# A change to a kernel

A Trainium2 kernel in raw Bass. Each change is traced through the code before it is run; then its result is given, and at the end why.

## The inputs

From the reference program:

~~~python
D_MODEL = 1024
BATCH = 1
SEQ = 1024
DEPTH = 2
DEC_BATCH = 8
DEC_SEQ = 4
PAST_LEN = 4096
PAGE_SIZE = 128
D_HEAD = 64
H_SB = 8
H_DSA = 8
KV_DSA = 2
H_IDX = 8
D_IDX = 64
DSA_TOPK = 256
Q_BLOCK = 128
ROPE_THETA = 10000.0
RK_N = 64
RK_H = D_MODEL // RK_N
RK_DECAY_LORA = 64
RK_AAA_LORA = 64
RK_GATE_LORA = 160
RK_GN_EPS = 64e-5
D_FF = 2816
CONV_W = 3
NORM_EPS = 1e-6
N_ATT_LAYERS = (DEPTH + 1) // 2
N_RWKV_LAYERS = DEPTH // 2
ATT_WIDTH = (H_SB + H_DSA) * D_HEAD
SPLIT_SIZES = (H_SB * D_HEAD, H_SB * D_HEAD, H_SB * D_HEAD,
               H_DSA * D_HEAD, KV_DSA * D_HEAD, KV_DSA * D_HEAD,
               H_IDX * D_IDX, D_IDX, H_IDX)
SPLIT_POINTS = [int(s) for s in np.cumsum(SPLIT_SIZES)[:-1]]
ATT_IN = int(sum(SPLIT_SIZES))
kernel_name = 'sb_dsa_rwkv7_convffn_step'
~~~

The reference program's inputs, by name, type and shape:

~~~text
x_prompt: float32 [1, 1024, 1024]
x_sample: float32 [8, 4, 1024]
cache_sb_k: float32 [1, 320, 128, 8, 64]
cache_sb_v: float32 [1, 320, 128, 8, 64]
cache_dsa_k: float32 [1, 320, 128, 2, 64]
cache_dsa_v: float32 [1, 320, 128, 2, 64]
cache_idx_k: float32 [1, 320, 128, 64]
page_table: int32 [8, 32]
state_wkv: float32 [1, 8, 16, 64, 64]
state_shift: float32 [1, 8, 1024]
state_ffn_conv: float32 [2, 8, 2, 5632]
norm_mix_pre: float32 [2, 1024]
norm_mix_post: float32 [2, 1024]
norm_ffn_pre: float32 [2, 1024]
norm_ffn_post: float32 [2, 1024]
att_w_in: float32 [1, 1024, 2888]
att_w_out: float32 [1, 1024, 1024]
rk_mix: float32 [1, 6, 1024]
rk_w_r: float32 [1, 1024, 1024]
rk_w_k: float32 [1, 1024, 1024]
rk_w_v: float32 [1, 1024, 1024]
rk_w_o: float32 [1, 1024, 1024]
rk_w0: float32 [1, 1024]
rk_w1: float32 [1, 1024, 64]
rk_w2: float32 [1, 64, 1024]
rk_a0: float32 [1, 1024]
rk_a1: float32 [1, 1024, 64]
rk_a2: float32 [1, 64, 1024]
rk_g1: float32 [1, 1024, 160]
rk_g2: float32 [1, 160, 1024]
rk_k_k: float32 [1, 1024]
rk_k_a: float32 [1, 1024]
rk_r_k: float32 [1, 16, 64]
rk_ln_w: float32 [1, 1024]
rk_ln_b: float32 [1, 1024]
ffn_w_up: float32 [2, 1024, 5632]
ffn_conv_w: float32 [2, 3, 5632]
ffn_conv_b: float32 [2, 5632]
ffn_w_down: float32 [2, 2816, 1024]
~~~

## The kernel

This version passes the check below. Parts that the changes do not touch are left out, as marked.

~~~python
from contextlib import ExitStack
import concourse.bass as bass
from concourse import mybir
F32 = mybir.dt.float32
BF16 = mybir.dt.bfloat16
I32 = mybir.dt.int32
ACT = mybir.ActivationFunctionType
ALU = mybir.AluOpType
AX = mybir.AxisListType
P = 128
D = 1024
KD = D // P
SEQ = 1024
NT = SEQ // P
NB, NQ = 8, 4
NS = NB * NQ
T = SEQ + NS
NCH = 3
CW = T // NCH
PAST = 4096
PAGE = 128
NPG = PAST // PAGE
DH = 64
HP = 4
# ... lines 25 to 28 left out
TOPK = 256
LOW = -3e38
OFF_KA, OFF_VA, OFF_QB, OFF_KB, OFF_VB, OFF_QI, OFF_KI, OFF_WI = 512, 1024, 1536, 2048, 2176, 2304, 2816, 2880
class Link:
    def __init__(self, eng, sem):
        self.eng, self.sem, self.base, self.n, self.start = eng, sem, 0, 0, 0
    def __call__(self, ins):
        ins.then_inc(self.sem, 1)
        self.n += 1
        self.eng.wait_ge(self.sem, self.base + self.n)
    def enter(self, i, per):
        self.start = self.base + self.n
        self.base, self.n = i * per + self.start, 0
    def leave(self, times, per):
        assert self.n == per, (self.n, per)
        self.base, self.n = self.start + times * per, 0
class Stage:
# ... lines 46 to 50 left out
    def sb(self, name, shape, dt=F32):
        return self.ctx.enter_context(self.nc.sbuf_tensor(f"{self.name}_{name}", shape, dt))
    def ps(self, name, shape, dt=F32):
        return self.ctx.enter_context(self.nc.psum_tensor(f"{self.name}_{name}", shape, dt))
    def sem(self, name):
        s = self.nc.alloc_semaphore(f"{self.name}_{name}")
        self.sems.append(s)
        return s
    def block(self):
        return self.ctx.enter_context(self.nc.Block())
# ... lines 61 to 72 left out
        made = s.sem("made")
        block = s.block()
# ... lines 75 to 100 left out
        tp = [s.ps(f"tp{i}", [P, KD, P]) for i in range(2)]
        loaded, turned, copied, saved = s.sem("loaded"), s.sem("turned"), s.sem("copied"), s.sem("saved")
        block = s.block()
# ... lines 104 to 126 left out
def stage_norm(nc, K, name, src, gain, dst, residual=None, square=None):
# ... lines 128 to 133 left out
        loaded, squared_a, squared_v, summed, rooted, inverted, scaled, added = (s.sem(x) for x in (
            "loaded", "squared_a", "squared_v", "summed", "rooted", "inverted", "scaled", "added"))
        block = s.block()
# ... lines 137 to 185 left out
        cos, sin, half = (free[:, i, :] for i in range(3))
        acc = [s.ps(f"acc{u}", [P, NCH, 512]) for u in range(2)]
        w_loaded = [s.sem(f"w_loaded{u}") for u in range(2)]
        tables, product, taken, steps = s.sem("tables"), s.sem("product"), s.sem("taken"), s.sem("steps")
        block = s.block()
# ... lines 191 to 282 left out
        row = [s.sb(f"row{i}", [P, 3, 512]) for i in range(2)]
        tp = [s.ps(f"tp{i}", [P, 3, 512]) for i in range(2)]
        turned, taken, stored, stepped = s.sem("turned"), s.sem("taken"), [s.sem(f"stored{i}") for i in range(2)], s.sem("stepped")
        block = s.block()
# ... lines 287 to 334 left out
CHOOSING = [qt for qt in range(NT) if (qt + 1) * P > TOPK]
CHOSEN_EARLY = CHOOSING
def index_scores(A, qt):
    at = sum((t + 1) * P for t in CHOOSING if t < qt)
# ... lines 339 to 345 left out
        block = s.block()
# ... lines 347 to 382 left out
def stage_stick_prompt(nc, K, A, oT):
    steps = [(qc, lt, par) for qc in range(2) for lt in range(qc * 4 + 3, -1, -1) for par in range(2)]
# ... lines 385 to 388 left out
        qc, lt, _ = steps[j]
        return max(lt - qc * 4, 0) * P
    B = 4
    with Stage(nc, "stick") as s:
        kst, qst = s.sb("kst", [P, SEQ]), s.sb("qst", [P, SEQ])
        capped, expd, sp_, wgt = (s.sb(x, [P, B, 512]) for x in ("capped", "expd", "softplus", "weight"))
        later = s.sb("later", [P, 2, B, 512])
        o_sb = s.sb("o_sb", [P, 512])
        best, passed = s.sb("best", [P, 8]), s.sem("passed")
# ... lines 398 to 404 left out
        block = s.block()
# ... lines 406 to 417 left out
                def scores(j):
                    qc, lt, par = steps[j]
                    c = col0(j)
                    pe.wait_ge(w_ready, n * i + j + 1)
                    h = slice(par * DH, par * DH + DH)
                    pe.matmul(z[j % B][:, c:512], kst[h, lt * P:(lt + 1) * P], qst[h, qc * 512 + c:qc * 512 + 512],
                              start=True, stop=False, skip_group_check=True).then_inc(z_ready, 1)
# ... lines 425 to 434 left out
                def output(j):
                    qc, lt, par = steps[j]
                    if j == first[qc]:
                        pe.wait_ge(o_copied, 2 * i + qc + 1)
                        pe.matmul(o[qc][:, :], K.zeros16[:, 0:P], K.zeros16[:, :], start=True, stop=False,
                                  skip_group_check=True)
                    if j in diag:
                        pe.wait_ge(w_masked, len(diag) * i + diag.index(j) + 1)
                    else:
                        pe.wait_ge(w_ready, n * i + j + 1 + B)
                    for q in range(col0(j) // P, 4):
                        last = pe.matmul(o[qc][:, q * P + par * DH:q * P + par * DH + DH], wgt[:, j % B, q * P:(q + 1) * P],
                                         A.vtok[:, lt, bass.ds(i * P + par * DH, DH)], start=False, stop=False,
                                         skip_group_check=True)
                    last.then_inc(w_used, 1)
# ... lines 450 to 490 left out
        def _(dve):
            dve.sem_inc(o_copied, 2)
            link = Link(dve, chain)
            sums = [j for j in range(n) if steps[j][1] > 0]
            rounds = [qt for _ in range(TOPK // 8 // HP) for qt in CHOSEN_EARLY]
            per = len(diag) + 2 * len(rounds)
            with dve.Fori(0, HP) as i:
                link.enter(i, per)
                for m in range(n + 3):
                    for qt in rounds[len(rounds) * m // (n + 3):len(rounds) * (m + 1) // (n + 3)]:
                        score = index_scores(A, qt)
# ... lines 502 to 523 left out
                    qc, lt, par = steps[j]
                    c = col0(j)
                    dve.wait_ge(ln_r, n * i + j + 1)
                    soft = sp_[:, j % B, c:512]
# ... lines 528 to 532 left out
                    if j in sums:
                        k = j // 2
                        new = later[:, par, (k + 1) % B, :]
# ... lines 536 to 544 left out
def stage_sparse_prompt(nc, K, A, oT):
    units = [(qt, h) for qt in range(NT) for h in range(8)]
    H = len(units)
    with Stage(nc, "sparse") as s:
        bias = s.sb("bias", [P, SEQ])
        best = s.sb("best", [P, 8])
        masked, prob, probT = ([s.sb(f"{x}{i}", [P, SEQ]) for i in range(2)] for x in ("masked", "prob", "probT"))
# ... lines 552 to 555 left out
        turned_ps = s.ps("turned", [P, 1024])
# ... lines 557 to 561 left out
        block = s.block()
# ... lines 563 to 567 left out
        def _(pe):
# ... lines 569 to 585 left out
            def output(j):
                qt, h = units[j]
                pe.wait_ge(p_taken, j + 1)
                if h == 0 and qt > 0:
                    pe.wait_ge(scaled, qt)
                for l in range(qt + 1):
                    last = pe.matmul(o[:, h * DH:(h + 1) * DH], probT[j % 2][:, l * P:(l + 1) * P],
                                     A.vtok[:, l, 512 + (h % 2) * DH:512 + (h % 2) * DH + DH], start=(l == 0), stop=(l == qt))
                last.then_inc(o_ready, 1)
                if h == 7:
                    pe.wait_ge(scaled, qt + 1)
                    if qt > 0:
                        pe.wait_ge(o_taken, qt)
                    for r in range(HP):
                        last = pe.transpose(oTp[:, r * P:(r + 1) * P], o_sb[:, r * P:(r + 1) * P], K.ident[:, :])
                    last.then_inc(o_turned, 1)
            for j in range(H):
# ... lines 603 to 605 left out
                if j >= 2:
                    output(j - 2)
            turn(H - 1)
            output(H - 2)
            output(H - 1)
        @block.scalar
        def _(act):
            act.preload_act_table_set("natural_log_exp_and_others")
            def take(j):
# ... lines 615 to 617 left out
                if j >= 2:
                    act.wait_ge(o_ready, j - 1)
                act.activation(probT[j % 2][:, 0:w], turned_ps[:, 0:w], ACT.Copy).then_inc(p_taken, 1)
            def finish(qt):
                act.wait_ge(o_turned, qt + 1)
                act.activation(oT[:, HP:2 * HP, qt * P:(qt + 1) * P], oTp[:, :].rearrange("p (r q) -> p r q", r=HP),
                               ACT.Copy).then_inc(o_taken, 1)
            for j, (qt, h) in enumerate(units):
# ... lines 626 to 629 left out
                act.activation(prob[j % 2][:, 0:w], masked[j % 2][:, 0:w], ACT.Exp, bias=negtop[j % 4][:, 0:1],
                               scale=DH ** -0.5, accum_out=total[qt % 2][:, h:h + 1]).then_inc(expd, 1)
# ... lines 632 to 638 left out
        def _(dve):
            link = Link(dve, chain)
            def normalise(qt):
                dve.wait_ge(expd, 8 * qt + 8)
                link(dve.reciprocal(inv[qt % 2][:, :], total[qt % 2][:, :]))
                dve.wait_ge(o_ready, 8 * qt + 8)
                if qt > 0:
                    dve.wait_ge(o_turned, qt)
                dve.tensor_tensor(o_sb[:, :].rearrange("p (h d) -> p h d", h=8), o[:, :].rearrange("p (h d) -> p h d", h=8),
                                  inv[qt % 2][:, :].unsqueeze(2).to_broadcast([P, 8, DH]), ALU.mult).then_inc(scaled, 1)
            for j, (qt, h) in enumerate(units):
                w = width(qt)
                if h == 0 and qt in CHOOSING:
                    score = index_scores(A, qt)
                    for _ in range(0 if qt in CHOSEN_EARLY else TOPK // 8):
                        link(dve.max(best[:, :], score))
                        link(dve.match_replace(score, best[:, :], score, LOW))
                    link(dve.tensor_scalar(bias[:, 0:w], score, LOW / 2, FILL, ALU.is_gt, ALU.mult))
                    link(dve.tensor_tensor(bias[:, w - P:w], bias[:, w - P:w], K.causal[:, :], ALU.add))
                if h == 0 and width(qt) <= TOPK:
                    link(dve.memset(bias[:, 0:w], 0.0))
                    link(dve.tensor_tensor(bias[:, w - P:w], bias[:, w - P:w], K.causal[:, :], ALU.add))
                dve.wait_ge(product, j + 1)
                if j >= 2:
                    dve.wait_ge(expd, j - 1)
                dve.tensor_tensor_reduce(masked[j % 2][:, 0:w], prod[j % 2][:, 0:w], bias[:, 0:w], 1.0, FILL, ALU.add, ALU.max,
                                         top[j % 4][:, :]).then_inc(masked_r, 1)
                dve.wait_ge(masked_r, j + 1)
                dve.tensor_scalar(negtop[j % 4][:, :], top[j % 4][:, :], -(DH ** -0.5), None, ALU.mult).then_inc(negated, 1)
                if h == 1 and qt > 0:
                    normalise(qt - 1)
            normalise(NT - 1)
def page_numbers(nc, eng, pages, at, n, n_pool):
    _, values = nc.values_load_multi_w_load_instructions(
        pages[0:1, bass.ds(at, n)], engines=[eng.engine], min_val=0, max_val=n_pool - 1,
# ... lines 674 to 901 stand in the diff
    NC = NPG // G
    CH = G * PAGE
    ic = I.cache_idx_k[0]
    n_pool = ic.shape[0]
    NR = 3
    order = [(c, b) for c in range(NC) for b in range(NB)]
    with Stage(nc, "sindex") as s:
        pages = s.sb("pages", [1, NB * NPG], I32)
        score = A.score
        ring = s.sb("ring", [P, NR, G, DH])
        kT = s.sb("kT", [P, 2, CH])
        relu = s.sb("relu", [P, 2, CH])
        qi = s.sb("qi", [DH, NB, 8, NQ])
        wi8, pick8, pick4 = s.sb("wi8", [8, NS]), s.sb("pick8", [8, 8, NQ]), s.sb("pick4", [NQ, 8, NQ])
        wall, same = s.sb("wall", [NS, NS]), A.same
        wsel = s.sb("wsel", [P, 2, NS])
        tp = [s.ps(f"tp{i}", [P, 512]) for i in range(2)]
        prod = [s.ps(f"prod{i}", [P, 512]) for i in range(2)]
        acc = [s.ps(f"acc{i}", [P, 512]) for i in range(2)]
        misc = s.ps("misc", [P, 512])
        (table, built, laid, small, small_taken, steps, turned, copied, product, relued, chunk_done, chunk_taken) = (
            s.sem(x) for x in ("table", "built", "laid", "small", "small_taken", "steps", "turned", "copied", "product",
                               "relued", "chunk_done", "chunk_taken"))
        arrived = [s.sem(f"arrived{i}") for i in range(NR)]
        block = s.block()
        N = len(order)
        @block.sync
        def _(sp):
            sp.dma_start(pages[:, :], I.page_table.rearrange("(o b) n -> o (b n)", o=1)).then_inc(table, 16)
            sp.wait_ge(table, 16)
            def load(n, b, c, cache, width, free):
                if free is not None:
                    sp.wait_ge(*free)
                numbers = page_numbers(nc, sp, pages, b * NPG + c * G, G, n_pool)
                for u in range(G):
                    sp.dma_start(ring[:, n % NR, u, 0:width], cache[bass.ds(numbers[u], 1)].rearrange("o p n -> p (o n)"))\
                      .then_inc(arrived[n % NR], 16)
            for n, (c, b) in enumerate(order):
                load(n, b, c, ic, DH, (turned, n - NR + 1) if n >= NR else None)
        @block.gpsimd
        def _(pool):
            for t in (pick8, pick4):
                pool.memset(t[:], 1.0).then_inc(built, 1)
            pool.memset(wsel[:], 0.0).then_inc(built, 1)
            pool.wait_ge(built, 3)
            for t, pattern, mul in ((pick8, [[-1, 8], [0, NQ]], 1), (pick4, [[0, 8], [-1, NQ]], 1)):
                pool.affine_select(out=t[:], in_=t[:], compare_op=ALU.is_equal, fill=0.0, base=0, pattern=pattern,
                                   channel_multiplier=mul).then_inc(built, 1)
        @block.tensor
        def _(pe):
            pe.wait_ge(built, 5)
            pe.transpose(misc[0:8, 0:NS], A.wtok[0:NS, NT, :], K.ident[0:NS, 0:NS]).then_inc(small, 1)
# ... lines 954 to 960 left out
            pe.wait_ge(laid, 1)
            def turn(n, width):
                pe.wait_ge(arrived[n % NR], 16 * G * (n // NR + 1))
                if n >= 2:
                    pe.wait_ge(copied, n - 1)
                for u in range(G):
                    last = pe.transpose(tp[n % 2][0:width, u * P:(u + 1) * P], ring[:, n % NR, u, 0:width], K.ident[:, :])
                last.then_inc(turned, 1)
            def index_product(n, b, keys, cols):
                if n >= 8 and n % 4 == 0:
                    pe.wait_ge(relued, n // 4 - 1)
                rows = slice(n % 4 * NS, (n % 4 + 1) * NS)
                pe.matmul(prod[n // 4 % 2][rows, 0:cols], qi[:, b, :, :].rearrange("p h q -> p (h q)"), keys,
                          start=True, stop=True).then_inc(product, 1)
            def index_sum(r, cols):
                c, half = r // 2, r % 2
# ... lines 977 to 1041 left out
def stage_sparse_sample(nc, K, A, I, O, oT):
    L = PAST + NQ
    G = 4
    NC = NPG // G
    CH = G * PAGE
    kc = I.cache_dsa_k[0].rearrange("n p g d -> n p (g d)")
    vc = I.cache_dsa_v[0].rearrange("n p g d -> n p (g d)")
    n_pool = kc.shape[0]
    NR = 3
    order = [(c, b) for c in range(NC) for b in range(NB)]
    with Stage(nc, "ssparse") as s:
        pages = s.sb("pages", [1, NB * NPG], I32)
# ... lines 1054 to 1056 left out
        ring = spare[:, 0:NR * G * P].rearrange("p (r u n) -> p r u n", r=NR, u=G)
        kT = s.sb("kT", [P, 2, CH])
        biasc = s.sb("biasc", [NS, 2, CH])
        qd = s.sb("qd", [P, NB, 2, HP, NQ])
        rep = s.sb("rep", [NS, NB, 8, NQ])
        vnew = spare[0:NQ, NR * G * P:(NR * G + NB) * P].rearrange("p (b n) -> p b n", b=NB)
        top, negtop, total, inv = (s.sb(x, [P, 2]) for x in ("top", "negtop", "total", "inv"))
        o_sb = s.sb("o_sb", [P, P])
        tp = [s.ps(f"tp{i}", [P, 512]) for i in range(2)]
# ... lines 1066 to 1072 left out
        arrived = [s.sem(f"arrived{i}") for i in range(NR)]
        block = s.block()
        N = len(order)
        @block.sync
        def _(sp):
# ... lines 1078 to 1080 left out
            def load(n, b, c, cache, width, free):
                if free is not None:
                    sp.wait_ge(*free)
                numbers = page_numbers(nc, sp, pages, b * NPG + c * G, G, n_pool)
                for u in range(G):
                    sp.dma_start(ring[:, n % NR, u, 0:width], cache[bass.ds(numbers[u], 1)].rearrange("o p n -> p (o n)"))\
                      .then_inc(arrived[n % NR], 16)
            for n, (c, b) in enumerate(order):
                load(n, b, c, kc, P, (turned, n - NR + 1) if n >= NR else None)
            for m in range(N):
                hb, c, b4 = m // (NC * 4), m % (NC * 4) // 4, m % 4
# ... lines 1092 to 1094 left out
        def _(pool):
# ... lines 1096 to 1098 left out
            pool.affine_select(out=rep[:], in_=rep[:], compare_op=ALU.is_equal, fill=0.0, base=0,
                               pattern=[[-NQ, NB], [0, 8], [-1, NQ]], channel_multiplier=1).then_inc(built, 1)
# ... lines 1101 to 1275 left out
def stage_linear(nc, K, name, src, kt, loads, n, dst, lead=None):
# ... lines 1277 to 1285 left out
        block = s.block()
# ... lines 1287 to 1326 left out
def attention_out_loads(w):
    W = w[0:HP * P].rearrange("(k p) n -> p k n", p=P)
    S = w[HP * P:].rearrange("(g r d) n -> g d r n", g=2, r=HP)
# ... lines 1330 to 1335 left out
        rows = s.sb("rows", [M, 4, P])
        tp = s.ps("tp", [P, 4, M])
        tq = s.ps("tq", [P, 2, 512])
        loaded, turned, taken = s.sem("loaded"), s.sem("turned"), s.sem("taken")
        block = s.block()
# ... lines 1341 to 1370 left out
        product, evacuated, conved, gelued, steps, zeroed = (s.sem(x) for x in (
            "product", "evacuated", "conved", "gelued", "steps", "zeroed"))
        block = s.block()
# ... lines 1374 to 1438 left out
        tp = [s.ps(f"tp{i}", [18, 4, P]) for i in range(2)]
        turned, taken, stored = s.sem("turned"), s.sem("taken"), s.sem("stored")
        block = s.block()
# ... lines 1442 to 1478 left out
        block = s.block()
# ... lines 1480 to 1485 left out
        rows = s.sb("rows", [P, 2, D])
        tp = [s.ps(f"tp{i}", [P, KD, P]) for i in range(2)]
        turned, taken = s.sem("turned"), s.sem("taken")
        stored = [s.sem(f"stored{i}") for i in range(2)]
        block = s.block()
# ... lines 1491 to 1517 left out
VECTORS = ("mix0", "mix1", "mix2", "mix3", "mix4", "mix5", "w0", "a0", "k_k", "k_a", "r_k", "ln_w", "ln_b")
CHUNK = 64
# ... lines 1520 to 1529 left out
        rows = s.sb("rows", [n_vec * KD, P])
# ... lines 1531 to 1533 left out
        tp = s.ps("tp", [P, n_vec * KD])
        tq = s.ps("tq", [P, KD, NB])
        tr = s.ps("tr", [1 + NB, KD, P])
        loaded, turned, taken, picked, stored = (s.sem(x) for x in ("loaded", "turned", "taken", "picked", "stored"))
        block = s.block()
        src = [I.rk_mix[0][j] for j in range(6)] + [x[0] for x in (I.rk_w0, I.rk_a0, I.rk_k_k, I.rk_k_a)]
# ... lines 1540 to 1572 left out
        block = s.block()
# ... lines 1574 to 1591 left out
        block = s.block()
# ... lines 1593 to 1639 left out
        rows = s.sb("rows", [NS, D])
        tp = s.ps("tp", [NS, KD, P])
        turned, taken, stored = s.sem("turned"), s.sem("taken"), s.sem("stored")
        block = s.block()
# ... lines 1644 to 1664 left out
        squared, summed, rooted, steps, filled = (s.sem(x) for x in ("squared", "summed", "rooted", "steps", "filled"))
        block = s.block()
# ... lines 1667 to 1704 left out
def stage_recurrence(nc, K, S, O, y):
    H = 16
    HG = 4
    with Stage(nc, "scan") as s:
        r, rate, kk, bb, kf, v = (s.sb(x, [P, KD, P]) for x in ("r", "rate", "kk", "bb", "kf", "v"))
        L, before, after, minus = (s.sb(x, [P, KD, P]) for x in ("L", "exp_before", "exp_after", "exp_minus"))
        AR = s.sb("AR", [P, KD, 2, P])
        BF = s.sb("BF", [P, 2, KD, P])
# ... lines 1713 to 1730 left out
        block = s.block()
# ... lines 1732 to 1975 left out
        st = s.sb("state", [P, DH, DH])
# ... lines 1977 to 1983 left out
        loaded, exped, steps, stored, vk_made, out_made = (s.sem(x) for x in (
            "loaded", "exped", "steps", "stored", "vk_made", "out_made"))
        block = s.block()
# ... lines 1987 to 2042 left out
        rows = s.sb("rows", [NS, D])
        tp = s.ps("tp", [P, KD, NS])
        loaded, turned, taken = s.sem("loaded"), s.sem("turned"), s.sem("taken")
        block = s.block()
# ... lines 2047 to 2060 left out
    VR, VW, VB = (VECTORS.index(x) for x in ("r_k", "ln_w", "ln_b"))
# ... lines 2062 to 2067 left out
        steps, product, rooted, filled, used = s.sem("steps"), s.sem("product"), s.sem("rooted"), s.sem("filled"), s.sem("used")
        loaded = [s.sem(f"loaded{i}") for i in range(2)]
        asked = s.sem("asked")
        block = s.block()
# ... lines 2072 to 2127 left out
    S.new = {n: nc.dram_tensor(f"s_{n}_new", (NS, D), F32).ap() for n in ("r", "rate", "kk", "bb", "kf", "v")}
# ... lines 2129 to 2164 left out
    def sb(c, name, shape, dt=F32):
        return c.enter_context(nc.sbuf_tensor(name, shape, dt))
    with ctx:
        K.ones, K.ident = sb(ctx, "ones", [P, P]), sb(ctx, "ident", [P, P])
        K.eps = sb(ctx, "eps", [P, 1])
        K.x_save = nc.dram_tensor("x_save", (P, KD, T), F32).ap()
        oT = sb(ctx, "oT", [P, KD, T])
        with ExitStack() as att:
            K.negones, K.tri, K.before, K.bound, K.causal = (
                sb(att, n, [P, P]) for n in ("negones", "tri", "before", "bound", "causal"))
            K.one = sb(att, "one", [P, 1])
            K.zeros16 = sb(att, "zeros16", [P, 512], BF16)
# ... lines 2177 to 2179 left out
            A.qa, A.ka, A.qb, A.qi = (sb(att, n, [P, HP, T]) for n in ("qa", "ka", "qb", "qi"))
# ... lines 2181 to 2183 left out
            A.vtok = sb(att, "vtok", [P, NT, 640])
# ... lines 2185 to 2191 left out
            with nc.sbuf_tensor("scores", [P, sum((qt + 1) * P for qt in CHOOSING)], F32) as A.scores:
# ... lines 2193 to 2243 left out
    I, O, K = Names(), Names(), Names()
# ... lines 2245 to 2248 left out
     I.rk_r_k, I.rk_ln_w, I.rk_ln_b, I.ffn_w_up, I.ffn_conv_w, I.ffn_conv_b, I.ffn_w_down) = (aps[n] for n in NAMES)
# ... lines 2250 to 2255 left out
~~~

## The check

Each version is built for the chip and then run in the instruction-level simulator with its race detector on. The run must end, and the outputs must be finite and agree with the reference within bounds. A version can fail by a data race, a semaphore race, a deadlock, NaN or inf, wrong values, a read of memory that it has not written, or a refusal by the build. The simulator fills memory that was never written with NaN and refuses most reads of bytes that still belong to an earlier tile.

## Change 1, to the kernel above

~~~diff
--- before.py
+++ after.py
@@ -674,228 +674,291 @@
         skip_runtime_bounds_check_because="the load that the page number addresses has its own check against the cache's end")
     return values
 def stage_stick_sample(nc, K, A, I, O, oT):
-    NP1 = NPG + 1
-    G = 8
-    NG = NPG // G
-    C = 32
+    CP = 2
+    CK = CP * PAGE
+    NC = NPG // CP
+    PP = 4 * CP
+    KR, VR = 12, 8
+    ROWS = 32
     kc = I.cache_sb_k[0].rearrange("n p h d -> n p (h d)")
     vc = I.cache_sb_v[0].rearrange("n p h d -> n p (h d)")
     n_pool = kc.shape[0]
+    steps = []
+    for half in range(2):
+        steps.append((half, None, None))
+        steps += [(half, c, half * NC + NC - 1 - c) for c in range(NC - 1, -1, -1)]
+    paged = [j for j, st in enumerate(steps) if st[1] is not None]
+    n_pages = NB * NPG
     with Stage(nc, "sstick") as s:
-        pages = s.sb("pages", [1, NB * NPG], I32)
-        kring, vring = s.sb("kring", [P, G, 512]), s.sb("vring", [P, G, 512])
-        kT = s.sb("kT", [P, 2, 512])
-        knew, vnew = s.sb("knew", [P, HP, P]), s.sb("vnew", [P, 512])
-        q, qnow = s.sb("q", [P, HP, NB, 8]), s.sb("qnow", [P, HP, 8])
-        new_q = s.sem("new_q")
-        ok, bound = s.sb("ok", [P, C]), s.sb("bound", [P, C])
-        soft, expd, later, wgt = (s.sb(x, [P, NP1 * C]) for x in ("soft", "expd", "later", "wgt"))
-        z = s.ps("z", [P, 3 * 512])
-        tp = [s.ps(f"tp{i}", [P, 512]) for i in range(2)]
-        o, o2 = s.ps("o", [P, 512]), s.ps("o2", [P, 512])
-        osb = s.sb("osb", [C, 512])
+        pages = s.sb("pages", [1, n_pages], I32)
+        kring = s.sb("kring", [P, KR, 512])
+        vring = A.qi[:, :, :].rearrange("p t n -> p (t n)")[:, 0:VR * 512].rearrange("p (r n) -> p r n", r=VR)
+        kT = s.sb("kT", [P, 2, HP, 4, CK])
+        qd = s.sb("qd", [P, 2, HP, 4, ROWS])
+        vnew = s.sb("vnew", [4 * NQ, 2, 512])
+        expd, soft, later, wgt = (s.sb(x, [P, 2, CK]) for x in ("expd", "soft", "later", "wgt"))
+        wT = s.sb("wT", [P, 2, CP, P])
+        osb = A.vtok[:, :, :].rearrange("p t n -> p (t n)")[:, 4608:5120]
+        ok, bound = s.sb("ok", [P, 4 * NQ]), s.sb("bound", [P, 4 * NQ])
+        row, at_row, col, at_col = s.sb("row", [P, 2], I32), s.sb("at_row", [P, 2]), s.sb("col", [P, 2, 4 * NQ], I32), s.sb("at_col", [P, 2, 4 * NQ])
         best, score = s.sb("best", [NS, 8]), A.score[:, 0:PAST + NQ]
-        o_copied, o_turned, passed, pe_passed = (s.sem(x) for x in ("o_copied", "o_turned", "passed", "pe_passed"))
-        (table, made, qmade, v_used, turned, new_k, new_v, z_ready, capped, exp_r, ln_r, sp_ready, masked, later_r,
-         summed, w_ready, w_masked, o_ready, o_taken, steps) = (s.sem(x) for x in (
-             "table", "made", "qmade", "v_used", "turned", "new_k", "new_v", "z_ready", "capped", "exp", "ln",
-             "sp_ready", "masked", "later", "summed", "w_ready", "w_masked", "o_ready", "o_taken", "steps"))
-        scored = s.sem("scored")
-        evac = [s.sem(f"evac{i}") for i in range(2)]
-        k_in = [s.sem(f"k_in{i}") for i in range(G)]
-        v_in = [s.sem(f"v_in{i}") for i in range(G)]
-        block = s.block()
-        banks = [(0, 512), (512, 1024), (1024, NP1 * C)]
+        tp = [s.ps(f"tp{i}", [P, 512]) for i in range(3)]
+        z = [s.ps(f"z{i}", [P, 512]) for i in range(2)]
+        wtp = s.ps("wtp", [P, 512])
+        o = [s.ps(f"o{i}", [P, 512]) for i in range(2)]
+        (table, new_v, numbered, built, laid, turned, kt_ready, scored, capped, exped, lned, softed, masked, summed, x_ready,
+         w_ready, w_bounded, w_turned, wt_ready, valued, o_done, o_copied, o_turned, o_taken, chosen) = (s.sem(x) for x in (
+             "table", "new_v", "numbered", "built", "laid", "turned", "kt_ready", "scored", "capped", "exped", "lned", "softed",
+             "masked", "summed", "x_ready", "w_ready", "w_bounded", "w_turned", "wt_ready", "valued", "o_done", "o_copied",
+             "o_turned", "o_taken", "chosen"))
+        k_in = [s.sem(f"k_in{i}") for i in range(KR)]
+        v_in = [s.sem(f"v_in{i}") for i in range(VR)]
+        block = s.block()
+        def cols(j):
+            return 4 * NQ if steps[j][1] is None else CK
         @block.sync
         def _(sp):
-            sp.dma_start(pages[:, :], I.page_table.rearrange("(o b) n -> o (b n)", o=1)).then_inc(table, 16)
-            sp.wait_ge(table, 16)
-            def load(b, cache, ring, used, arrived):
-                with sp.Fori(0, NG) as g:
-                    numbers = page_numbers(nc, sp, pages, b * NPG + g * G, G, n_pool)
-                    for u in range(G):
-                        sp.wait_ge(used, b * NPG + g * G + u + 1)
-                        sp.dma_start(ring[:, u, :], cache[bass.ds(numbers[u], 1)].rearrange("o p n -> p (o n)"))\
-                            .then_inc(arrived[u], 16)
-            def new_values(b):
-                sp.wait_ge(o_taken, b + 1)
-                sp.dma_start(vnew[0:NQ, :], O.sb_v_s[0][bass.ds(b, 1)].rearrange("o t h d -> (o t) (h d)")).then_inc(new_v, 16)
-            load(0, kc, kring, turned, k_in)
-            with sp.Fori(1, NB) as b:
-                load(b, kc, kring, turned, k_in)
-                load(b - 1, vc, vring, v_used, v_in)
-                sp.wait_ge(made, 7)
-                new_values(b - 1)
-            load(NB - 1, vc, vring, v_used, v_in)
-            new_values(NB - 1)
+            with nc.allow_non_contiguous_dma(reason="1 KiB of page numbers, in the order of the loads"):
+                for b in range(NB):
+                    half, b4 = b // 4, b % 4
+                    dst = pages[0:1, half * 4 * NPG:(half + 1) * 4 * NPG].rearrange("o (m b) -> o m b", b=4)[:, :, b4]
+                    sp.dma_start(dst, I.page_table[b:b + 1, :]).then_inc(table, 16)
+            for half in range(2):
+                sp.dma_start(vnew[:, half, :], O.sb_v_s[0][half * 4:half * 4 + 4].rearrange("b t h d -> (b t) (h d)")).then_inc(new_v, 16)
+            sp.wait_ge(table, 16 * NB)
+            k_numbers, v_numbers = {}, {}
+            def numbers(p):
+                half, c, _ = steps[paged[p]]
+                return page_numbers(nc, sp, pages, half * 4 * NPG + c * PP, PP, n_pool)
+            def load_k(t):
+                if t % PP == 0:
+                    k_numbers[t // PP] = numbers(t // PP)
+                if t >= KR:
+                    sp.wait_ge(turned, t - KR + 1)
+                number = k_numbers[t // PP][t % PP]
+                sp.dma_start(kring[:, t % KR, :], kc[bass.ds(number, 1)].rearrange("o p n -> p (o n)")).then_inc(k_in[t % KR], 16)
+            def load_v(t):
+                if t % PP == 0:
+                    v_numbers[t // PP] = numbers(t // PP)
+                if t >= VR:
+                    sp.wait_ge(valued, t - VR + 1)
+                number = v_numbers[t // PP][t % PP]
+                sp.dma_start(vring[:, t % VR, :], vc[bass.ds(number, 1)].rearrange("o p n -> p (o n)")).then_inc(v_in[t % VR], 16)
+            for t in range(KR):
+                load_k(t)
+            for t in range(n_pages):
+                if t + KR < n_pages:
+                    load_k(t + KR)
+                load_v(t)
         @block.gpsimd
         def _(pool):
-            pool.memset(knew[:, :, :], 0.0).then_inc(made, 1)
-            pool.memset(vnew[:, :], 0.0).then_inc(made, 1)
-            pool.memset(q[:, :, :, :], 0.0).then_inc(made, 1)
-            pool.memset(ok[:, :], 1.0).then_inc(made, 1)
-            pool.memset(bound[:, :], 3e38).then_inc(made, 1)
-            pool.wait_ge(made, 5)
-            for m in (ok, bound):
-                v = m[:, :].rearrange("p (h q) -> p h q", q=NQ)
-                pool.affine_select(out=v, in_=v, compare_op=ALU.is_gt, fill=0.0, base=0, pattern=[[0, 8], [1, NQ]],
-                                   channel_multiplier=-1).then_inc(made, 1)
-            with pool.Fori(0, NB) as b:
-                pool.wait_ge(w_ready, b + 1)
-                pool.wait_ge(qmade, 8)
-                pool.tensor_copy(qnow[:, :, :], q[:, :, bass.ds(b, 1), :].rearrange("p f o n -> p f (o n)")).then_inc(new_q, 1)
-                pool.tensor_copy(knew[:, :, 0:NQ], A.ka[:, :, bass.ds(SEQ + b * NQ, NQ)]).then_inc(new_k, 1)
+            pool.memset(qd[:], 0.0).then_inc(built, 1)
+            pool.iota(row[:, 0:1], [[0, 1]], base=0, channel_multiplier=1).then_inc(built, 1)
+            pool.iota(row[:, 1:2], [[0, 1]], base=0, channel_multiplier=1).then_inc(built, 1)
+            pool.iota(col[:, 0, :].rearrange("p (b t) -> p b t", t=NQ), [[1, 4], [0, NQ]], base=0, channel_multiplier=0).then_inc(built, 1)
+            pool.iota(col[:, 1, :].rearrange("p (b t) -> p b t", t=NQ), [[0, 4], [1, NQ]], base=0, channel_multiplier=0).then_inc(built, 1)
         @block.tensor
         def _(pe):
-            pe.sem_inc(turned, G)
-            pe.sem_inc(v_used, G)
-            pe.sem_inc(scored, 2)
-            pe.wait_ge(qmade, 8)
-            def keys(b):
-                pe.wait_ge(w_ready, b + 1)
-                for c0, c1 in banks:
-                    pe.matmul(z[:, c0:c1], K.zeros16[:, 0:P], K.zeros16[:, 0:c1 - c0], start=True, stop=False,
-                              skip_group_check=True)
-                def score(k, page, f):
-                    at = page * C + f * 8
-                    return pe.matmul(z[:, at:at + 8], k, qnow[:, f, :], start=False, stop=False, skip_group_check=True)
-                pe.wait_ge(new_q, b + 1)
-                for page in range(NPG + 2):
-                    side = page % 2
-                    pe.wait_ge(evac[side], b * (NPG // 2) + page // 2 + 1)
-                    if page < NPG:
-                        pe.wait_ge(k_in[page % G], 16 * (b * NG + page // G + 1))
-                        for f in range(HP):
-                            last = pe.transpose(tp[side][:, f * P:(f + 1) * P], kring[:, page % G, f * P:(f + 1) * P], K.ident[:, :])
-                        last.then_inc(turned, 1)
-                    if page >= 2:
-                        for f in range(HP):
-                            last = score(kT[:, side, f * P:(f + 1) * P], page - 2, f)
-                        last.then_inc(scored, 1)
-                pe.wait_ge(new_k, b + 1)
+            pe.wait_ge(laid, 8)
+            def turn_pages(j):
+                p = paged.index(j)
+                for i in range(PP):
+                    t = p * PP + i
+                    pe.wait_ge(k_in[t % KR], 16 * (t // KR + 1))
+                    if t >= 3:
+                        pe.wait_ge(kt_ready, t - 2)
+                    for f in range(HP):
+                        last = pe.transpose(tp[t % 3][:, f * P:(f + 1) * P], kring[:, t % KR, f * P:(f + 1) * P], K.ident[:, :])
+                    last.then_inc(turned, 1)
+            def scores(j):
+                half, c, _ = steps[j]
+                if c is not None:
+                    pe.wait_ge(kt_ready, PP * (paged.index(j) + 1))
+                if j >= 2:
+                    pe.wait_ge(x_ready, j - 1)
                 for f in range(HP):
-                    last = score(knew[:, f, :], NPG, f)
-                last.then_inc(z_ready, 1)
-            def sums(b):
-                pe.wait_ge(later_r, b + 1)
-                for c0, c1 in banks:
-                    last = pe.matmul(z[:, c0:c1], K.tri[:, :], soft[:, c0:c1], start=False, stop=True, skip_group_check=True)
-                    if c0 < NPG * C:
-                        last = pe.matmul(z[:, c0:c1], K.negones[:, :], later[:, c0 + C:c1 + C], start=False, stop=True,
+                    if c is None:
+                        new = A.ka[:, f, SEQ + half * 4 * NQ:SEQ + (half + 1) * 4 * NQ]
+                        last = pe.matmul(z[j % 2][:, 0:4 * NQ], qd[:, half, f].rearrange("p b r -> p (b r)"), new, start=f == 0, stop=f == HP - 1,
                                          skip_group_check=True)
-                last.then_inc(summed, 1)
-            def values(b):
-                pe.wait_ge(o_taken, b + 1)
-                pe.wait_ge(w_masked, b + 1)
-                for page in range(NPG):
-                    pe.wait_ge(v_in[page % G], 16 * (b * NG + page // G + 1))
-                    pe.matmul(o[0:C, :], wgt[:, page * C:(page + 1) * C], vring[:, page % G, :], start=page == 0, stop=False)\
-                      .then_inc(v_used, 1)
-                pe.wait_ge(new_v, 16 * (b + 1))
-                pe.matmul(o[0:C, :], wgt[:, NPG * C:NP1 * C], vnew[:, :], start=False, stop=True).then_inc(o_ready, 1)
-                pe.wait_ge(o_copied, b + 1)
-                pe.sem_inc(pe_passed, 1)
+                        continue
+                    for b in range(4):
+                        last = pe.matmul(z[j % 2][b * ROWS:(b + 1) * ROWS, 0:CK], qd[:, half, f, b, :],
+                                         kT[:, paged.index(j) % 2, f, b, :], start=f == 0, stop=f == HP - 1, skip_group_check=True)
+                last.then_inc(scored, 1)
+            def turn_weights(j):
+                n = cols(j)
+                if steps[j][1] is None:
+                    pe.wait_ge(w_bounded, steps[j][0] + 1)
+                else:
+                    pe.wait_ge(w_ready, j + 1)
+                if j >= 1:
+                    pe.wait_ge(wt_ready, j)
+                for u in range(0, n, P):
+                    w = min(P, n - u)
+                    last = pe.transpose(wtp[0:w, u:u + P], wgt[:, j % 2, u:u + w], K.ident[:, :])
+                last.then_inc(w_turned, 1)
+            def values(j):
+                half, c, _ = steps[j]
+                pe.wait_ge(wt_ready, j + 1)
+                if c is None:
+                    pe.wait_ge(new_v, 32)
+                    pe.matmul(o[half][:, :], wT[0:4 * NQ, j % 2, 0, :], vnew[:, half, :], start=True, stop=False, skip_group_check=True)
+                    return
+                p = paged.index(j)
+                for u in range(CP):
+                    for b in range(4):
+                        t = p * PP + u * 4 + b
+                        pe.wait_ge(v_in[t % VR], 16 * (t // VR + 1))
+                        last = pe.matmul(o[half][b * ROWS:(b + 1) * ROWS, :], wT[:, j % 2, u, b * ROWS:(b + 1) * ROWS], vring[:, t % VR, :],
+                                         start=False, stop=c == 0 and u == CP - 1, skip_group_check=True)
+                        last.then_inc(valued, 1)
+            def turn_output(half):
+                pe.wait_ge(o_copied, half + 1)
                 for f in range(HP):
-                    last = pe.transpose(o2[:, f * C:(f + 1) * C], osb[:, f * P:(f + 1) * P], K.ident[0:C, 0:C])
+                    last = pe.transpose(o[half][:, f * P:(f + 1) * P], osb[:, f * P:(f + 1) * P], K.ident[:, :])
                 last.then_inc(o_turned, 1)
-            keys(0)
-            sums(0)
-            with pe.Fori(1, NB) as b:
-                keys(b)
-                values(b - 1)
-                sums(b)
-            values(NB - 1)
+            for j in range(len(steps)):
+                if steps[j][1] is not None:
+                    turn_pages(j)
+                if j >= 1:
+                    turn_weights(j - 1)
+                scores(j)
+                if j >= 1:
+                    values(j - 1)
+                if j == NC + 3:
+                    turn_output(0)
+            turn_weights(len(steps) - 1)
+            values(len(steps) - 1)
+            turn_output(1)
         @block.scalar
         def _(act):
             act.preload_act_table_set("natural_log_exp_and_others")
-            act.sem_inc(w_ready, 1)
-            act.sem_inc(evac[0], 1)
-            act.sem_inc(evac[1], 1)
-            def take_keys(b):
-                for page in range(NPG):
-                    side = page % 2
-                    act.wait_ge(turned, b * NPG + page + 1 + G)
-                    act.wait_ge(scored, b * NPG + page + 1)
-                    act.activation(kT[:, side, :], tp[side][:, :], ACT.Copy).then_inc(evac[side], 1)
-            def weights(b):
-                act.wait_ge(summed, b + 1)
-                act.activation(wgt[:, 0:1024], z[:, 0:1024], ACT.Exp)
-                act.activation(wgt[:, 1024:NP1 * C], z[:, 1024:NP1 * C], ACT.Exp).then_inc(w_ready, 1)
-            def softplus(b):
-                act.wait_ge(capped, b + 1)
-                act.activation(expd[:, :], soft[:, :], ACT.Exp).then_inc(exp_r, 1)
-                act.wait_ge(exp_r, b + 1)
-                act.activation(expd[:, :], expd[:, :], ACT.Ln, bias=K.one[:, 0:1]).then_inc(ln_r, 1)
-            take_keys(0)
-            softplus(0)
-            act.wait_ge(summed, 1)
-            weights(0)
-            with act.Fori(1, NB) as b:
-                take_keys(b)
-                softplus(b)
-                weights(b)
+            def take_keys(j):
+                p = paged.index(j)
+                for i in range(PP):
+                    t = p * PP + i
+                    act.wait_ge(turned, t + 1)
+                    if i == 0 and p >= 2:
+                        act.wait_ge(scored, paged[p - 2] + 1)
+                    act.activation(kT[:, p % 2, :, i % 4, (i // 4) * P:(i // 4 + 1) * P], tp[t % 3][:, :].rearrange("p (f n) -> p f n", f=HP),
+                                   ACT.Copy).then_inc(kt_ready, 1)
+            def softplus(j):
+                n = cols(j)
+                act.wait_ge(capped, j + 1)
+                act.activation(expd[:, j % 2, 0:n], expd[:, j % 2, 0:n], ACT.Exp).then_inc(exped, 1)
+                act.wait_ge(exped, j + 1)
+                act.activation(expd[:, j % 2, 0:n], expd[:, j % 2, 0:n], ACT.Ln, bias=K.one[:, 0:1]).then_inc(lned, 1)
+            def weights(j):
+                n = cols(j)
+                act.wait_ge(x_ready, j + 1)
+                act.activation(wgt[:, j % 2, 0:n], wgt[:, j % 2, 0:n], ACT.Exp).then_inc(w_ready, 1)
+            take_keys(paged[0])
+            for j in range(len(steps)):
+                softplus(j)
+                ahead = j + 1 < len(steps) and steps[j + 1][1] is not None and j + 1 != paged[0]
+                if ahead:
+                    p = paged.index(j + 1)
+                    for i in range(PP):
+                        t = p * PP + i
+                        act.wait_ge(turned, t + 1)
+                        if i == 0 and p >= 2:
+                            act.wait_ge(scored, paged[p - 2] + 1)
+                        act.activation(kT[:, p % 2, :, i % 4, (i // 4) * P:(i // 4 + 1) * P],
+                                       tp[t % 3][:, :].rearrange("p (f n) -> p f n", f=HP), ACT.Copy).then_inc(kt_ready, 1)
+                        if i == 3:
+                            weights(j)
+                else:
+                    weights(j)
         @block.vector
         def _(dve):
-            dve.sem_inc(o_taken, 1)
-            link = Link(dve, steps)
-            shifts = (1, 2, 4, 8, 16, 32)
-            ROUNDS = TOPK // 8 // NB
-            PER = len(shifts) + 2 * ROUNDS
-            def choose():
-                for _ in range(ROUNDS):
-                    dve.sem_inc(passed, 1)
-                    link(dve.max(best[:, :], score))
-                    dve.sem_inc(passed, 1)
-                    link(dve.match_replace(score, best[:, :], score, LOW))
-            def chain(b):
-                dve.wait_ge(z_ready, b + 1)
-                dve.tensor_scalar(soft[:, :], z[:, 0:NP1 * C], 40.0, None, ALU.min).then_inc(capped, 1)
-                dve.wait_ge(ln_r, b + 1)
-                link(dve.tensor_tensor(soft[:, :], expd[:, :], z[:, 0:NP1 * C], ALU.max))
-                dve.tensor_tensor(soft[:, NPG * C:], soft[:, NPG * C:], ok[:, :], ALU.mult).then_inc(masked, 1)
-                dve.wait_ge(masked, b + 1)
-                src = soft
-                for m, sh in enumerate(shifts):
-                    w = (NP1 - sh) * C
-                    if m == 0:
-                        dve.tensor_copy(later[:, w:NP1 * C], soft[:, w:NP1 * C])
-                    op = dve.tensor_tensor(later[:, 0:w], src[:, 0:w], src[:, sh * C:NP1 * C], ALU.add)
-                    src = later
-                    if m == len(shifts) - 1:
-                        op.then_inc(later_r, 1)
-                    else:
-                        link(op)
-            def mask_new(b):
-                v = wgt[:, NPG * C:]
-                dve.wait_ge(w_ready, b + 2)
-                dve.tensor_tensor(v, v, bound[:, :], ALU.min).then_inc(w_masked, 1)
-            def output(b):
-                dve.wait_ge(o_ready, b + 1)
-                dve.tensor_copy(osb[:, :], o[0:C, :]).then_inc(o_copied, 1)
-                dve.wait_ge(o_turned, b + 1)
+            link = Link(dve, chosen)
+            dve.wait_ge(built, 5)
+            dve.tensor_scalar(row[:, 0:1], row[:, 0:1], 5, None, ALU.logical_shift_right).then_inc(numbered, 1)
+            dve.tensor_scalar(row[:, 1:2], row[:, 1:2], NQ - 1, None, ALU.bitwise_and).then_inc(numbered, 1)
+            dve.tensor_copy(at_col[:, :, :], col[:, :, :]).then_inc(numbered, 1)
+            dve.wait_ge(numbered, 3)
+            dve.tensor_copy(at_row[:, :], row[:, :]).then_inc(numbered, 1)
+            dve.wait_ge(numbered, 4)
+            dve.tensor_scalar(ok[:, :], at_col[:, 0, :], at_row[:, 0:1], None, ALU.is_equal).then_inc(numbered, 1)
+            dve.tensor_scalar(bound[:, :], at_col[:, 1, :], at_row[:, 1:2], None, ALU.is_lt).then_inc(numbered, 1)
+            dve.wait_ge(numbered, 6)
+            dve.tensor_tensor(ok[:, :], ok[:, :], bound[:, :], ALU.mult).then_inc(numbered, 1)
+            dve.wait_ge(numbered, 7)
+            dve.tensor_scalar(bound[:, :], ok[:, :], 3e38, None, ALU.mult).then_inc(numbered, 1)
+            for par in range(2):
+                rows = slice(par * DH, par * DH + DH)
+                for f in range(HP):
+                    h = 2 * f + par
+                    dve.tensor_copy(qd[rows, :, f, :, h * NQ:(h + 1) * NQ], A.qa[rows, f, SEQ:T].rearrange("p (a b t) -> p a b t", a=2, t=NQ))\
+                       .then_inc(laid, 1)
+            dve.wait_ge(numbered, 8)
+            def cap(j):
+                n = cols(j)
+                dve.wait_ge(scored, j + 1)
+                if j >= 2:
+                    dve.wait_ge(softed, j - 1)
+                dve.tensor_scalar(expd[:, j % 2, 0:n], z[j % 2][:, 0:n], 40.0, None, ALU.min).then_inc(capped, 1)
+            def chain(j):
+                half, c, _ = steps[j]
+                n = cols(j)
+                dve.wait_ge(lned, j + 1)
+                dve.tensor_tensor(soft[:, j % 2, 0:n], expd[:, j % 2, 0:n], z[j % 2][:, 0:n], ALU.max).then_inc(softed, 1)
+                dve.wait_ge(softed, j + 1)
+                if c is None:
+                    dve.tensor_tensor(soft[:, j % 2, 0:n], soft[:, j % 2, 0:n], ok[:, :], ALU.mult).then_inc(masked, 1)
+                    dve.wait_ge(masked, half + 1)
+                    carry = 0.0
+                else:
+                    carry = later[:, (j - 1) % 2, 0:1]
+                backwards = soft[:, j % 2, 0:n][:, ::-1]
+                dve.tensor_tensor_scan(later[:, j % 2, 0:n][:, ::-1], backwards, backwards, carry, ALU.add, ALU.max).then_inc(summed, 1)
+                dve.wait_ge(summed, j + 1)
+                if j >= 2:
+                    dve.wait_ge(w_turned, j - 1)
+                dve.tensor_tensor(wgt[:, j % 2, 0:n], z[j % 2][:, 0:n], later[:, j % 2, 0:n], ALU.subtract).then_inc(x_ready, 1)
+                if c is None:
+                    dve.wait_ge(w_ready, j + 1)
+                    dve.tensor_tensor(wgt[:, j % 2, 0:n], wgt[:, j % 2, 0:n], bound[:, :], ALU.min).then_inc(w_bounded, 1)
+            def take_weights(j):
+                n = cols(j)
+                dve.wait_ge(w_turned, j + 1)
+                if j >= 2 and steps[j - 2][1] is not None:
+                    dve.wait_ge(valued, PP * (paged.index(j - 2) + 1))
+                if steps[j][1] is None:
+                    dve.tensor_copy(wT[0:n, j % 2, 0, :], wtp[0:n, 0:P]).then_inc(wt_ready, 1)
+                else:
+                    dve.tensor_copy(wT[:, j % 2, :, :], wtp[:, 0:CP * P].rearrange("p (u n) -> p u n", u=CP)).then_inc(wt_ready, 1)
+            def copy_output(half):
+                dve.wait_ge(valued, PP * NC * (half + 1))
+                dve.tensor_copy(osb, o[half][:, :]).then_inc(o_copied, 1)
+            def output(half):
+                dve.wait_ge(o_turned, half + 1)
                 for par in range(2):
                     rows = slice(par * DH, par * DH + DH)
                     for f in range(HP):
-                        at = f * C + f * 8 + par * NQ
-                        last = dve.tensor_copy(oT[rows, f, bass.ds(SEQ + b * NQ, NQ)], o2[rows, at:at + NQ])
-                last.then_inc(o_taken, 1)
-            dve.wait_ge(made, 7)
-            for par in range(2):
-                rows = slice(par * DH, par * DH + DH)
-                for f in range(HP):
-                    dve.tensor_copy(q[rows, f, :, par * NQ:par * NQ + NQ],
-                                     A.qa[rows, f, SEQ:T].rearrange("p (b t) -> p b t", t=NQ)).then_inc(qmade, 1)
-            choose()
-            chain(0)
-            mask_new(0)
-            with dve.Fori(1, NB) as b:
-                link.enter(b - 1, PER)
-                choose()
-                chain(b)
-                output(b - 1)
-                mask_new(b)
-                link.leave(NB - 1, PER)
-            output(NB - 1)
+                        at = (2 * f + par) * NQ
+                        src = o[half][rows, f * P:(f + 1) * P].rearrange("p (b x) -> p b x", b=4)[:, :, at:at + NQ]
+                        dst = oT[rows, f, SEQ + half * 4 * NQ:SEQ + (half + 1) * 4 * NQ].rearrange("p (b t) -> p b t", t=NQ)
+                        dve.tensor_copy(dst, src).then_inc(o_taken, 1)
+            def choose():
+                link(dve.max(best[:, :], score))
+                link(dve.match_replace(score, best[:, :], score, LOW))
+            for j in range(len(steps)):
+                cap(j)
+                if j >= 1:
+                    take_weights(j - 1)
+                if steps[j][1] is not None:
+                    choose()
+                chain(j)
+                if j == NC + 1:
+                    copy_output(0)
+                if j == NC + 5:
+                    output(0)
+            take_weights(len(steps) - 1)
+            copy_output(1)
+            output(1)
+            dve.wait_ge(o_taken, 16)
 def stage_index_sample(nc, K, A, I):
     L = PAST + NQ
     G = 4
~~~

### Trace

1. Hunks, in order.
   - Constants: CP=2, CK=256, NC=16, PP=8, KR=12, VR=8, and a `steps` list of 34.
   - Buffers: `kring`, `kT`, `vnew` and softplus buffers resized; `qd` and `wT` added; `vring` is placed in A.qi and `osb` in A.vtok; index tiles `row`, `col`.
   - PSUM: tp×3, z×2, wtp, o×2.
   - Semaphores: 25 named, plus 12 k_in and 8 v_in.
   - sync: page table reordered, all loads unrolled.
   - gpsimd: one memset and four iotas.
   - tensor: page turns, scores, weight turns, values, output turns.
   - scalar: key copies, softplus, weights.
   - vector: masks, `qd`, a reversed scan, `take_weights`, outputs, `choose`.

2. PSUM count: eight tiles of [P, 512] fp32 make 8 × 2 KiB = 16 KiB. That is exactly the eight banks, provided nothing outside holds PSUM; no printed outer line does.

3. Page order. `dst` puts page m of batch b4 at half·128 + 4m + b4. `numbers(p)` reads 8 entries from half·128 + 8c, so i = 4u + b stands for page 2c+u. ACT writes `kT[:, p % 2, :, i % 4, (i // 4) * P:...]`, hence b = i%4, u = i//4. `values` uses `t = p * PP + u * 4 + b`. All three agree. The table wait is 16·8 = 128, the full count of eight DMAs.

4. Does the sync queue block the PE? SP's order is load_k(t+12), then load_v(t). For p=5, `turn_pages` needs k through t=47, which is issued at loop t=35. Earlier in the queue is load_v(34), needing valued ≥ 27. At that point values of p=3 are complete, so valued = 32. Then values(p=4) needs v through 39. Before load_v(39) stands load_k(51), needing turned ≥ 40, and turned is already 48. At the half boundary, v 127 sits behind load_k(139), needing turned ≥ 128, which p=15 has supplied. First trip: t<12 and t<8 take no wait. Last trip: `t + KR < n_pages` stops the k loads. No cycle arises here.

5. Ring reuse. load_k waits turned ≥ t−11, which covers t−12; load_v waits valued ≥ t−7, which covers t−8. Each slot has its own semaphore with a multiple of 16 to wait for, so two transfers never share a partial count.

6. ACT against PE and DVE. Step 0: scores(0), cap(0), softplus(0), chain(0), weights(0). ACT first runs `take_keys(paged[0])`, which waits turned 1..8. PE reaches `turn_pages(1)` after scores(0) without needing ACT, and t=3 waits kt_ready 1. For j=1, ACT copies pages 8..11 and then waits x_ready 2. DVE reaches that through cap(1), take_weights(0) (w_turned 1 is issued before scores(1)) and chain(1). PE in `turn_pages(2)` stalls at page 15 at most until ACT resumes. This closes.

7. Boundary j=16..18. At j=16 `ahead` is false, since step 17 is the new-key step, so weights(16) runs directly. At j=17 `ahead` is true with p=16. PE at 17 runs turn_weights(16), scores(17) and values(16). DVE at 17 runs take_weights(16), chain(17), then `copy_output(0)` waiting valued 128, which values(16) gives. PE at 19 turns the output after o_copied 1; DVE at 21 waits o_turned 1. The tail runs turn_weights(33), values(33), copy_output(1), turn_output(1), all in producing order.

8. PSUM hazards. tp[t%3] is rewritten after kt_ready t−2, so page t−3 has been copied. z[j%2] is rewritten after x_ready j−1, the last of its three DVE reads. wtp waits wt_ready j. o[0] is copied after its last matmul and transposed into only after `o_copied`. Every cross-engine pair on a bank has a wait.

9. Is `wT` protected when step j−2 is the new-key step, where the `valued` wait is skipped? take_weights(19) waits w_turned 20, set by turn_weights(19) at PE step 20, after values(17) at PE step 18. The Trainium skill's TensorE page says matmuls start and complete in program order, so the read has finished.

10. SBUF double buffers. expd[j%2] is rewritten after softed j−1. wgt is rewritten after w_turned j−1, which follows ACT's exponential. kT[p%2] is rewritten after `scored` of paged[p-2]. The carry `later[:, (j - 1) % 2, 0:1]` was covered by summed j in the previous chain.

11. Accumulation flags. The paged scores start per quadrant with f==0; the Trainium skill's PSUM page limits the clear to the bank and the quadrants written, so the four batches keep apart. In o[half], the new-key matmul with start=True writes 128 rows × 512 columns, and the later 32-row matmuls accumulate. Masked weights are zero, so foreign batches add nothing.

12. Arithmetic. Row = 32b + 4h + q: row>>5 gives the batch and row&3 the query. `is_lt` makes key t < query q, the same strict rule as the removed affine_select. The scan computes max(soft+state, soft); soft is non-negative, so this is an inclusive suffix sum. Chunks run from c=15 to 0, with element 0 as the carry. Then z minus the sum is exponentiated, which is the stick-breaking weight. The new-key step starts from 0.0, and column 0 holds the row's masked total.

13. Output. Row 32b+4h+q is transposed to a column within chunk f; `at = (2 * f + par) * NQ` with rows par·64 picks the right head features. Shapes are [64, 4, 4] on both sides.

14. Top-k rounds: one per paged step gives 32 = TOPK/8; the removed form ran 4 × 8 = 32. The Link count is plain, since no loop remains.

15. Aliases. vring takes 4096 of A.qi's 4·1056 = 4224 columns, and osb takes columns 4608..5119 of vtok's 5120. Sparse prompt still needs vtok[:, 7, 512:640]; the stage order is in left-out lines. Since `choose` consumes the index scores, index_sample has already used A.qi. No printed line shows a later reader.

16. Operand legality. Each DVE operation has at most one PSUM input, and paired SBUF inputs start at partition 0. iota runs on Pool in SBUF. The reversed `[:, ::-1]` view is a step of −1 along the free dimension. Integer shift and mask act on int32 in place, with waits on `numbered`.

17. Space. The stage's new tensors total about 77,232 bytes against about 62,368 before. The resident total cannot be formed from printed lines. SP also keeps page numbers for k and v alive together, 16 to 24 values; the register allocator is not shown.

18. Forecast: no fault is found in ordering, values or operands. The remaining risk is a build refusal over space or registers, or an alias that a left-out stage still reads. The riskiest new access is the skipped `valued` wait on wT, closed by `dve.wait_ge(w_turned, j + 1)` with in-order matmul completion. A pass is expected.

Verdict before the run: it passes the check (chance of passing: 76 in 100).

### Result

The version passed the check. It also gave the right result on a Trainium2 chip.

## Why change 1 passed

A near version deadlocked:

~~~text
DeadlockException: Deadlock detected!
simulate(): machine quiescent with 14 timeline(s) still parked — deadlock:
  Core 0: PE waits for DVE, DVE waits for ACT, ACT waits for PE.
  The program has branches, so an instruction said to be still to come may never run.
  Core 0: PE is stuck at I-13565 (Matmult, kernel.py:819): sstick_o_copied (Sem121) is 0 and must be >= 1. DVE I-16059 (TensorCopy, kernel.py:931) would add 1, but comes 12 instructions after I-16040, where DVE is stuck; 1 more instruction would add to it.
[cut]
~~~

From that version to this one:

~~~diff
--- before.py
+++ after.py
@@ -814,9 +814,9 @@
                                          start=False, stop=c == 0 and u == CP - 1, skip_group_check=True)
                         last.then_inc(valued, 1)
-                if c == 0:
-                    pe.wait_ge(o_copied, half + 1)
-                    for f in range(HP):
-                        last = pe.transpose(o[half][:, f * P:(f + 1) * P], osb[:, f * P:(f + 1) * P], K.ident[:, :])
-                    last.then_inc(o_turned, 1)
+            def turn_output(half):
+                pe.wait_ge(o_copied, half + 1)
+                for f in range(HP):
+                    last = pe.transpose(o[half][:, f * P:(f + 1) * P], osb[:, f * P:(f + 1) * P], K.ident[:, :])
+                last.then_inc(o_turned, 1)
             for j in range(len(steps)):
                 if steps[j][1] is not None:
@@ -827,6 +827,9 @@
                 if j >= 1:
                     values(j - 1)
+                if j == NC + 3:
+                    turn_output(0)
             turn_weights(len(steps) - 1)
             values(len(steps) - 1)
+            turn_output(1)
         @block.scalar
         def _(act):
@@ -927,7 +930,8 @@
                 else:
                     dve.tensor_copy(wT[:, j % 2, :, :], wtp[:, 0:CP * P].rearrange("p (u n) -> p u n", u=CP)).then_inc(wt_ready, 1)
-            def output(half):
+            def copy_output(half):
                 dve.wait_ge(valued, PP * NC * (half + 1))
                 dve.tensor_copy(osb, o[half][:, :]).then_inc(o_copied, 1)
+            def output(half):
                 dve.wait_ge(o_turned, half + 1)
                 for par in range(2):
@@ -948,7 +952,10 @@
                     choose()
                 chain(j)
-                if j == NC + 2:
+                if j == NC + 1:
+                    copy_output(0)
+                if j == NC + 5:
                     output(0)
             take_weights(len(steps) - 1)
+            copy_output(1)
             output(1)
             dve.wait_ge(o_taken, 16)
~~~

It was easiest to break at the first half's end, where ACT's exponential of step 17 is interleaved with key copies. Step 17 holds the new keys, so `chain(17)` ends on `dve.wait_ge(w_ready, j + 1)`. ACT issues `weights(17)` only at `if i == 3`, after copying pages 128 to 131, which PE transposes in `turn_pages(18)`. PE must therefore leave step 17 without needing anything DVE does after `chain(17)`.

The passing code keeps this: `values(16)` ends without a wait, `copy_output(0)` follows `chain(17)`, and PE asks for `o_copied` only in `turn_output(0)` at `j == NC + 3`, step 19, after `turn_pages(18)`.

The near version waited `pe.wait_ge(o_copied, half + 1)` inside `values(16)`, at PE step 17, while DVE copied at `NC + 2` = 18. The message fits: PE is stuck with `sstick_o_copied` at 0 needing 1, and the engines wait PE on DVE, DVE on ACT, ACT on PE. DVE's I-16040 is likely the new-key minimum waiting for `w_ready` 18; the message does not name it. ACT likely waits for a `turned` count above 128.

The rule comes from code and message: a wait must not stand ahead of same-engine work that its own producer needs.

The trace in hindsight. The forecast was right. Step 7 comes nearest: it places `copy_output(0)` after `chain(17)` and the output turn at PE step 19, the order that matters. It notes that `ahead` is true at j=17, yet never follows `weights(17)` behind the copies of pages 128 to 131, nor the `w_ready` 18 wait in `chain(17)`, so it does not show why step 19 is safe. Step 6 ran the same interleave correctly for j=1.

Step 17's "16 to 24 values" is too high: each group of 8 page numbers is used up before the next group for the same cache is loaded, so at most 8 for k and 8 for v, 16 in all, are needed at once. The SBUF totals of 77,232 and 62,368 bytes recount exactly.

Step 2's outer PSUM, step 15's aliases and step 17's resident space and registers rested on left-out lines or the allocator; the pass settles these for this build and these inputs. The chip run also gave the right result.

To carry over. When unrolled engine streams are software-pipelined, check each wait at a phase boundary: follow its producer's engine back through interleaved work, and see whether that needs instructions queued behind the wait itself.
